# A change to a kernel

A Trainium2 kernel in raw Bass. Each change is traced through the code before it is run; then its result is given, and at the end why.

## The inputs

From the reference program:

~~~python
D_MODEL = 1024
BATCH = 1
SEQ = 1024
DEPTH = 2
DEC_BATCH = 1
DEC_SEQ = 64
PAST_LEN = 2048
CHUNK = 64
N_EVEN = (DEPTH + 1) // 2
N_ODD = DEPTH // 2
PLE_DIM = 256
D_A = D_MODEL // 2
CONV_W = 3
H_F = 8
HD_F = 64
D_F = H_F * HD_F
D_MIX = D_A + D_F
IN_COLS = 3 * D_A + 3 * D_F + H_F
IN_SPLITS = (D_A, 2 * D_A, 3 * D_A, 3 * D_A + D_F, 3 * D_A + 2 * D_F, 3 * D_A + 3 * D_F)
QBLK = 128
HD_R = 64
H_R = D_MODEL // HD_R
LORA_W = 64
LORA_A = 64
LORA_G = 128
D_FF = -(-8 * D_MODEL // (3 * 256)) * 256
NORM_EPS = 1e-6
GN_EPS = 64e-5
L2_EPS = 1e-12
NEG_INF = -1e30
RWKV_NAMES = ('r_mu', 'r_w_r', 'r_w_k', 'r_w_v', 'r_w_o', 'r_w0', 'r_w1', 'r_w2', 'r_a0', 'r_a1', 'r_a2',
              'r_g1', 'r_g2', 'r_k_k', 'r_k_a', 'r_r_k', 'r_ln_w', 'r_ln_b')
kernel_name = 'hybrid_conv_fox_rwkv7_stream_step'
~~~

The reference program's inputs, by name, type and shape:

~~~text
x_prompt: float32 [1, 1024, 1024]
x_sample: float32 [1, 64, 1024]
p_prompt: float32 [2, 1, 1024, 256]
p_sample: float32 [2, 1, 64, 256]
cache_k: float32 [1, 1, 2048, 8, 64]
cache_v: float32 [1, 1, 2048, 8, 64]
cache_logf: float32 [1, 1, 2048, 8]
state_conv: float32 [1, 1, 2, 512]
state_shift: float32 [1, 1, 1024]
state_wkv: float32 [1, 1, 16, 64, 64]
mix_norm_pre: float32 [2, 1024]
mix_norm_post: float32 [2, 1024]
ffn_norm_pre: float32 [2, 1024]
ffn_norm_post: float32 [2, 1024]
e_w_in: float32 [1, 1024, 3080]
e_b_f: float32 [1, 8]
e_conv_w: float32 [1, 3, 512]
e_w_out: float32 [1, 1024, 1024]
r_mu: float32 [1, 6, 1024]
r_w_r: float32 [1, 1024, 1024]
r_w_k: float32 [1, 1024, 1024]
r_w_v: float32 [1, 1024, 1024]
r_w_o: float32 [1, 1024, 1024]
r_w0: float32 [1, 1024]
r_w1: float32 [1, 1024, 64]
r_w2: float32 [1, 64, 1024]
r_a0: float32 [1, 1024]
r_a1: float32 [1, 1024, 64]
r_a2: float32 [1, 64, 1024]
r_g1: float32 [1, 1024, 128]
r_g2: float32 [1, 128, 1024]
r_k_k: float32 [1, 1024]
r_k_a: float32 [1, 1024]
r_r_k: float32 [1, 16, 64]
r_ln_w: float32 [1, 1024]
r_ln_b: float32 [1, 1024]
f_w_gate: float32 [2, 1024, 2816]
f_w_up: float32 [2, 1024, 2816]
f_w_down: float32 [2, 2816, 1024]
ple_norm: float32 [2, 1024]
ple_gate: float32 [2, 1024, 1024]
ple_proj: float32 [2, 256, 1024]
~~~

## The kernel

This version passes the check below. Parts that the changes do not touch are left out, as marked.

~~~python
from contextlib import ExitStack, contextmanager
import numpy as np
import concourse.bass as bass
from concourse import mybir
F32 = mybir.dt.float32
F32R = mybir.dt.float32r
BF16 = mybir.dt.bfloat16
U8 = mybir.dt.uint8
ALU = mybir.AluOpType
ACT = mybir.ActivationFunctionType
AX_X = mybir.AxisListType.X
P = 128
D = 1024
KT = D // P
# ... lines 15 to 18 left out
T = S0 + DEC
NCH = 3
CH = T // NCH
# ... lines 22 to 32 left out
C = 64
# ... lines 34 to 39 left out
SLOTS = 4
SLOT = HALF * P
WCOLS = KT * P
# ... lines 43 to 53 left out
MIXER = 2 * NF + 4 * KT + 2 * KT
CHUNKS = [3 * 8 + 5, 3 * 8 + 5 + MIXER + 6 + 4 * KT]
# ... lines 56 to 64 left out
NL = len(LEVELS) - 1
class Tally:
    def __init__(self, engine):
        self.engine, self.n, self.per, self.i = engine, {}, {}, None
    def val(self, name, off=0):
        base = self.n.get(name, 0) + off
        if self.per.get(name):
            return self.i * self.per[name] + base
        return base
    def some(self, name, off=0):
        return bool(self.per.get(name)) or self.n.get(name, 0) + off > 0
    def up(self, name, k=1):
        self.n[name] = self.n.get(name, 0) + k
        return self.val(name)
    @contextmanager
    def loop(self, times, **per):
        before = dict(self.n)
# ... lines 82 to 89 left out
    def unit(self):
        s = self.n.get("mm_done", 0) % 2
        return s, self.up("mm_done"), self.up(f"read{s}")
    def skip(self, units):
        for _ in range(units):
            self.unit()
    def chunk(self):
        slot = self.n.get("chunk", 0) % SLOTS
        self.up("chunk")
        return slot, self.up(f"w{slot}", 16)
    def skip_chunks(self, chunks):
        for _ in range(chunks):
            self.chunk()
def build_trunk(nc, I, O, stop=99):
    ctx = ExitStack()
    with ctx:
        def sb(name, shape, dt=F32):
            return ctx.enter_context(nc.sbuf_tensor(name, shape, dt))
        def sem(name):
            return ctx.enter_context(nc.semaphore(name))
        def scratch(name, shape):
            return nc.dram_tensor(name, shape, F32, kind="Internal").ap()
        with ExitStack() as rounded:
            Hr, Ar, Br, Wr, TMr, DWr = (rounded.enter_context(nc.sbuf_tensor(n, shape, F32R)) for n, shape in (
# ... lines 114 to 117 left out
        B = sb("B", [P, NF, T])
        W = sb("W", [P, SLOTS, WCOLS])
# ... lines 120 to 134 left out
        ps = ctx.enter_context(nc.psum_tensor("ps", [P, 8, 512], F32))
        Af = A[:, :, :].rearrange("p a n -> p (a n)")
        Bf = B[:, :, :].rearrange("p a n -> p (a n)")
        Tf = TM[:, :, :].rearrange("p a n -> p (a n)")
        Brf = Br[:, :, :].rearrange("p a n -> p (a n)")
        UPPER = {"first": (Br[:, NF - 1, 0:KT * P], TMr[:, 3, 0:KT * P]),
# ... lines 141 to 146 stand in the diff
            m = t.n.get("wh", 0)
            t.up("wh")
            return UPPER[t.stage][m % 2]
        def enter(t, stage):
            t.stage, t.n["wh"] = stage, 0
        WV = KT * DA
        wv, wvl, wvh = Bf[:, 8 * T:8 * T + WV], Brf[:, 8 * T:8 * T + WV], Brf[:, 12 * T:12 * T + WV]
        Hf = H[:, :, :].rearrange("p a n -> p (a n)")
# ... lines 155 to 160 stand in the diff
        EXP = [Tf[:, SEQ * j:SEQ * j + SEQ].rearrange("p (h n) -> p h n", h=2) for j in range(3)]
        EXPS = [Tf[:, SEQ * j:SEQ * j + 512].rearrange("p (a h n) -> p a h n", a=4, h=2) for j in range(3)]
        CKT = Bf[:, o_ + 32:o_ + 32 + 8 * (8 + NBLK)].rearrange("p (k h) -> p k h", h=HF)
        zcol = Bf[:, o_ + 240:o_ + 241]
        MB = [Hf[:, SEQ * f:SEQ * f + SEQ].rearrange("p (h n) -> p h n", h=2) for f in range(2)]
        MBS = [Hf[:, 512 * b:512 * b + P] for b in range(2)]
# ... lines 167 to 174 left out
        HEAD = [slice(0, C), slice(C, P)]
        Lb = [{n: B[:, 4 * u + j, :] for j, n in enumerate("rkwa")} for u in range(2)]
# ... lines 177 to 181 left out
        def part(cols):
# ... lines 183 to 189 left out
        for _ in range(2):
# ... lines 191 to 217 left out
        def c3(ap):
            return ap.rearrange("p (c n) -> p c n", c=NCH)
        def pset(s):
            return ps[:, NCH * s:NCH * s + NCH, 0:CH]
        d_cum = scratch("d_cum", [HF, SEQ])
        d_cums = scratch("d_cums", [HF, NALL])
        d_x = {n: scratch(f"d_{n}", [NPAIR, P, T]) for n in
               ("w", "a", "g", "r", "k", "sum")}
        d_h = scratch("d_h", [P, KT, T])
        d_y = scratch("d_y", [P, KT, T])
        d_bk = scratch("d_bk", [NPAIR, P, (NCHUNK + 1) * P])
# ... lines 229 to 243 stand in the diff
        block = ctx.enter_context(nc.Block())
        @block.sync
        def _(sp):
            t = Tally(sp)
            def chunk(src, n, rows=P):
                w = t.n.get("chunk", 0)
                slot = w % SLOTS
                t.up("chunk")
                if t.some("chunk", -3):
                    sp.wait_ge(S["w_used"], t.val("chunk", -3))
                sp.dma_start(W[0:rows, slot, 0:n], src).then_inc(S[f"w{slot}"], 16)
            for dst, src in ((cst[:, :], I["cst"]), (vec[:, :, :], I["vecs"]), (convw[:, :, :], I["convw"]),
                             (convs[:, :, :], I["convs"]), (bf[:, :], I["bf"]), (TM[:, 3, 0:len(LEVELS) * C], I["lvl"])):
                sp.dma_start(dst, src).then_inc(S["setup"], 16)
            for j in range(KT):
                sp.dma_start(H[:, j, :], I["x"][:, j, :]).then_inc(S["x_in"], 16)
            sp.dma_start(Bf[:, 8 * T:8 * T + KT * 512], I["wv"]).then_inc(S["wv_in"], 16)
            for j in range(2 * NA):
                chunk(I["wqk"][j], KT * P)
            chunk(I["wf"], KT * HF)
            for j in range(3 * NA):
                chunk(I["wconv"][j], KT * P)
            with t.loop(2, chunk=4) as i:
                for j in range(4):
                    chunk(I["wout"][bass.ds(i * 4 + j, 1)].rearrange("a p n -> (a p) n"), KT * P)
            def channel_mixer(l):
                for half in range(2):
                    with t.loop(HALF // 2, chunk=4) as i:
                        for j in range(4):
                            chunk(I["wgu"][l, bass.ds(i * 4 + (2 * HALF * half + j), 1)].rearrange("a p n -> (a p) n"), KT * P)
                    for j in range(2):
                        chunk(I["wgu"][l, 2 * HALF * (half + 1) - 2 + j], KT * P)
                    with t.loop(KT // 2, chunk=4) as i:
                        for j in range(2):
                            w2 = I["wdown"][l, bass.ds(i * 4 + (2 * j + half), 1)].rearrange("a p n -> (a p) n")
                            chunk(w2[:, 0:DOWN[0] * P], DOWN[0] * P)
                            chunk(w2[:, DOWN[0] * P:HALF * P], DOWN[1] * P)
                t.up("p_in", 16)
                sp.wait_ge(S["normed"], KT * (5 * l + 3) + 1)
                sp.dma_start(B[:, 0:NP_, :], I["p"][l]).then_inc(S["p_in"], 16)
                with t.loop(KT // 2, chunk=4) as i:
                    for j in range(2):
                        chunk(I["wpg"][l, bass.ds(i * 2 + j, 1)].rearrange("a p n -> (a p) n"), KT * P)
                        chunk(I["wpp"][l, bass.ds(i * 2 + j, 1)].rearrange("a p n -> (a p) n"), NP_ * P)
# ... lines 288 to 298 stand in the diff
                    chunk(I["wrkv"][bass.ds(i * 4 + j, 1)].rearrange("a p n -> (a p) n"), KT * P)
            with t.loop(2, chunk=4) as i:
                for j in range(4):
                    chunk(I["wo"][bass.ds(i * 4 + j, 1)].rearrange("a p n -> (a p) n"), KT * P)
            channel_mixer(1)
        @block.tensor
        def _(pe):
            t = Tally(pe)
            def first_use(ins):
                ins.then_inc(S["w_used"], 1)
            def unit(chunks, xs, cols=P, rows=P, ws=None):
                s, mm, rd = t.unit()
                pe.wait_ge(S[f"read{s}"], t.val(f"read{s}", -1))
                n, total = 0, sum(chunks)
                for count in chunks:
                    w = t.n.get("chunk", 0)
                    slot = w % SLOTS
                    t.up("chunk")
                    t.up("w_used")
                    pe.wait_ge(S[f"w{slot}"], t.up(f"w{slot}", 16))
                    for j in range(count):
                        for c in range(NCH):
                            ins = nc.tensor.matmul(
                                ps[0:cols, NCH * s + c, 0:CH], W[0:rows, slot, j * cols:(j + 1) * cols],
                                xs[n][0:rows, c * CH:(c + 1) * CH], start=(n == 0), stop=(n == total - 1))
                            if j == 0 and c == 0:
                                first_use(ins)
                        n += 1
                ins.then_inc(S["mm_done"], 1)
            def split_unit(xh, xl, cols=P, arriving=False, chunks=(KT,), mids=False):
# ... lines 329 to 331 left out
                for count in chunks:
                    slot, _ = t.chunk()
                    t.up("w_used")
                    pe.wait_ge(S["wl_ready"], t.up("wl_ready"))
                    wh, wl = wh_of(t), Wr[:, slot, 0:KT * P]
                    for j in range(count):
# ... lines 338 to 340 left out
                        if mids:
                            pe.wait_ge(S["mid_split"], t.up("mid_split"))
# ... lines 343 to 553 left out
            pe.wait_ge(S["o_read"], halves(2 * NA))
# ... lines 555 to 558 left out
            def channel_mixer():
# ... lines 560 to 565 left out
                for half in range(2):
# ... lines 567 to 577 left out
                    with t.loop(KT // 2 - 1, chunk=4, w_used=4, wl_ready=4, wh=4, mm_done=2, read0=1, read1=1,
# ... lines 579 to 581 left out
                enter(t, "mixer")
                norm()
                t.up("normed", KT)
                norm_direct()
                t.up("normed", KT)
                xh = [Br[:, NP_ + j, :] for j in range(KT)]
                for j in range(2):
                    split_unit(xh, xl, arriving=(j == 0))
                    if j == 0:
                        pe.wait_ge(S["p_in"], t.up("p_in", 16))
                    unit([NP_], [B[:, 0, :], B[:, 1, :]])
                with t.loop(KT // 2 - 1, chunk=4, w_used=4, wl_ready=2, wh=2, mm_done=4, read0=2, read1=2,
                            w0=16, w1=16, w2=16, w3=16):
                    for j in range(2):
                        split_unit(xh, xl)
                        unit([NP_], [B[:, 0, :], B[:, 1, :]])
            channel_mixer()
            if stop < 2:
                return
# ... lines 601 to 628 stand in the diff
            for n in range(2):
                t.up("xn_ready", KT)
                split_units(KT, xh, xlow[(n + 1) % 2])
            t.up("xn_ready", KT)
            enter(t, "value")
            pe.wait_ge(S["xl_ready"], t.up("xl_ready", KT))
            with t.loop(2, mm_done=12, read0=6, read1=6, key_sq=4, rk_ready=4, chunk=4, w_used=4, w0=16, w1=16, w2=16, w3=16,
                        wl_ready=4, wh=4):
                for u in range(4):
                    pe.wait_ge(S["key_sq"], t.up("key_sq"))
                    sums(k("pair"), TM[:, 1, :])
                    split_unit(xh, xlow[1])
                    pe.wait_ge(S["rk_ready"], t.up("rk_ready"))
# ... lines 642 to 644 left out
            def heads(g):
                return [(4 * g + a, a, h, slice(C * h, C * h + C)) for a in range(4) for h in range(2)]
# ... lines 647 to 649 left out
            def gram(c, g):
                if g == 0:
                    await_("z_dup")
                    pe.wait_ge(S["tok_read"], t.val("tok_read"))
                else:
                    pe.wait_ge(S["g_ready"], t.val("g_done"))
# ... lines 656 to 660 left out
                ins.then_inc(S["g_done"], 1)
                t.up("g_done")
            def turn_n(c, g):
                await_("g_ready")
                pe.wait_ge(S["n_ready"], t.val("n_done"))
                pe.wait_ge(S["oo_read"], t.val("oo_read", 1))
# ... lines 667 to 672 left out
                ins.then_inc(S["n_done"], 1)
            def token_major(c, g):
                pe.wait_ge(S["tok_read"], t.val("tok_read"))
                pe.wait_ge(S["g_ready"], t.val("g_done"))
# ... lines 677 to 682 left out
                ins.then_inc(S["tok_done"], 1)
                t.up("tok_read", 2)
            def y(c, l, g):
                await_("m_first" if l == 0 else "m_ready")
                if l == 0:
                    await_("n_ready")
                    if c:
                        await_("m_ready")
# ... lines 691 to 693 left out
                ins.then_inc(S["y_done"], 1)
            def z(l, g):
                await_("mt_ready")
                await_("y_ready")
# ... lines 698 to 700 left out
                ins.then_inc(S["z_done"], 1)
            def pu(g, a, r):
                return ps[r, PU_BANK + g, C * a:C * a + C]
            def from_state(c, g):
                await_("c_in")
# ... lines 706 to 741 left out
            def chunk(c, prepare=True):
                n = c + 1
                y(n, 0, 0)
                turn_n(n, 1)
                from_state(c, 0)
                y(n, 0, 1)
                z(0, 0)
                from_state(c, 1)
                z(0, 1)
                y(n, 1, 0)
                solve(c, 0)
                y(n, 1, 1)
                z(1, 0)
                solve(c, 1)
                token_major(n, 0)
                z(1, 1)
                y(n, 2, 0)
                outputs(c, 0)
                y(n, 2, 1)
                z(2, 0)
                to_state(c, 0)
                token_major(n, 1)
                z(2, 1)
                y(n, 3, 0)
                outputs(c, 1)
                y(n, 3, 1)
                z(3, 0)
                if prepare:
                    gram(c + 2, 0)
                z(3, 1)
                y(n, 4, 0)
                to_state(c, 1)
                y(n, 4, 1)
                z(4, 0)
                if prepare:
                    gram(c + 2, 1)
                z(4, 1)
                if prepare:
                    turn_n(c + 2, 0)
# ... lines 781 to 799 left out
            with t.loop(3, z_dup=4, g_done=8, g_ready=8, tok_read=16, n_done=8, m_first=8, m_ready=8 * NL, n_ready=8, mt_ready=8 * NL,
                        y_ready=8 * NL, c_in=8, a_ready=8, u_ready=8, oo_read=8):
# ... lines 802 to 831 left out
        def _(act):
# ... lines 833 to 904 left out
                        act.wait_ge(S["x_ready"], 2 * groups(p - 1, len(COLS) if f else FIRST_HALF[1]))
                    nc.scalar.activation(MB[f], ps[:, 0:2, :], ACT.Copy).then_inc(S["mb_read"], 1)
                else:
                    act.wait_ge(S["x_ready"], 2 * (groups(p - 1) if p > NA else groups(p - 1, FIRST_HALF[1])))
# ... lines 909 to 923 left out
                act.wait_ge(S["v_done"], groups(p, last) + 1)
# ... lines 925 to 961 left out
            def channel_mixer(l):
# ... lines 963 to 978 left out
                for half in range(2):
# ... lines 980 to 986 left out
                    if half == 0:
                        for j in range(KT):
                            s, mm, rd = t.unit()
                            act.wait_ge(S["mm_done"], mm)
                            if j < 2:
                                act.wait_ge(S["mid_split"], t.val("mid_ready"))
                            else:
                                act.wait_ge(S[f"y_out{j % 2}"], t.val(f"y_out{j % 2}"))
                            nc.scalar.activation(c3(TM[:, j % 2, :]), pset(s), ACT.Copy).then_inc(S[f"read{s}"], 1)
                            t.up(f"y_out{j % 2}", 16)
                act.wait_ge(S["mid_split"], t.val("mid_ready"))
# ... lines 998 to 1005 left out
                with t.loop(KT // 2, mm_done=4, read0=2, read1=2, h_ready=2) as i:
                    for j in range(2):
                        s, mm, rd = t.unit()
                        act.wait_ge(S["mm_done"], mm)
                        act.wait_ge(S["h_ready"], t.val("h_ready", -1))
                        nc.scalar.activation(c3(TM[:, j, :]), pset(s), ACT.Sigmoid).then_inc(S[f"read{s}"], 1)
                        t.up("h_ready")
                        t.skip(1)
            act.wait_ge(S["o_read"], halves(2 * NA))
# ... lines 1015 to 1019 left out
            act.wait_ge(S["h_ready"], t.val("h_ready"))
# ... lines 1021 to 1023 left out
            act.wait_ge(S["dve_p"], t.up("dve_p"))
            def mix(n, k0=0, k1=KT):
                for kt in range(k0, k1):
                    j = t.n.get("xn_tmp", 0) % 2
                    if t.some("xn_tmp", -1):
                        act.wait_ge(S["xn_ready"], t.val("xn_tmp", -1))
                    nc.scalar.activation(TM[:, j, :], A[:, kt, :], ACT.Copy,
                                         scale=mub[:, n, kt:kt + 1]).then_inc(S["xn_tmp"], 1)
                    t.up("xn_tmp")
            def stage_first(func, bias):
                for n in range(KT):
# ... lines 1035 to 1040 left out
                    nc.scalar.activation(c3(B[:, 18 + j, :]), pset(s), func,
                                         bias=v1(bias, n)).then_inc(S[f"read{s}"], 1)
            def stage(func=ACT.Copy, bias=None):
                with t.loop(2, mm_done=4, read0=2, read1=2, xs0=16, xs1=16, xs2=16, xs3=16) as i:
                    for j in range(4):
# ... lines 1046 to 1050 left out
                        nc.scalar.activation(c3(B[:, 18 + j, :]), pset(s), func, **kw).then_inc(S[f"read{s}"], 1)
            def staged(n, bufs):
# ... lines 1053 to 1056 left out
                t.up(f"xs{j}", 16)
                nc.scalar.activation(c3(B[:, 18 + j, :]), pset(s), ACT.Copy).then_inc(S[f"read{s}"], 1)
            def upper_mixed(b, kt):
                act.wait_ge(S["xn_ready"], t.val("xn_tmp", kt + 1 - KT))
                nc.scalar.activation(Hr[:, kt, :], B[:, 8 * b + kt, :], ACT.Copy).then_inc(S["xh_ready"], 1)
            def hidden(slot, rows, func):
# ... lines 1063 to 1079 stand in the diff
                upper_mixed(1, n)
            mix(2)
            for n in range(KT):
                staged(n, 2)
            for n in range(KT):
                upper_mixed(0, n)
            for n in range(KT):
                if n < 2:
                    mix(3, 4 * n, 4 * n + 4)
                staged(n, 2)
# ... lines 1090 to 1092 left out
            act.wait_ge(S["xn_ready"], t.val("xn_tmp"))
            with t.loop(2, l_in0=2 * 64, l_in1=2 * 64, act_p=16, dve_p=8, mm_done=12, read0=6, read1=6, key_scaled=4,
                        key_sq=4, key_max=4, key_log=4, xs0=64, xs1=64) as i:
                for u in range(4):
                    pair, key, L = i * 4 + u, key2[u % 2], Lb[u % 2]
                    act.wait_ge(S[f"l_in{u % 2}"], t.up(f"l_in{u % 2}", 64))
                    nc.scalar.activation(key, L["k"], ACT.Copy,
                                         scale=vec[:, V["kk"], bass.ds(pair, 1)]).then_inc(S["key_scaled"], 1)
                    act.wait_ge(S["key_scaled"], t.up("key_scaled"))
                    nc.scalar.activation(TM[:, 1, :], key, ACT.Square).then_inc(S["key_sq"], 1)
                    t.up("key_sq")
                    nc.scalar.activation(L["w"], L["w"], ACT.Copy, scale=-DECAY).then_inc(S["act_p"], 1)
# ... lines 1105 to 1110 left out
                    act.wait_ge(S["dve_p"], t.up("dve_p"))
                    nc.scalar.activation(expL, cumL, ACT.Exp).then_inc(S["act_p"], 1)
                    nc.scalar.activation(expnL, cumL, ACT.Exp, scale=-1.0).then_inc(S["act_p"], 1)
                    act.wait_ge(S["act_p"], t.up("act_p"))
# ... lines 1115 to 1118 left out
                    act.wait_ge(S["dve_p"], t.up("dve_p"))
                    nc.scalar.activation(L["w"], L["w"], ACT.Exp).then_inc(S["act_p"], 1)
# ... lines 1121 to 1125 left out
                    nc.scalar.activation(c3(B[:, 18 + u % 2, :]), pset(s), ACT.Copy).then_inc(S[f"read{s}"], 1)
                    s, mm, rd = t.unit()
                    act.wait_ge(S["mm_done"], mm)
                    nc.scalar.activation(c3(TM[:, 2, :]), pset(s), ACT.Copy).then_inc(S[f"read{s}"], 1)
            def half_of(bank, o):
                return ps[:, bank, o:o + 256].rearrange("p (a n) -> p a n", a=4)
            def take_y(g):
                act.wait_ge(S["y_done"], t.up("y_done"))
                nc.scalar.activation(Y[:, 4 * g:4 * g + 4, :], half_of(g, 0), ACT.Copy).then_inc(S["y_ready"], 1)
            def turned_n(c, g):
                act.wait_ge(S["n_done"], t.up("n_done"))
                nc.scalar.activation(AB[c % 2][:, 4 * g:4 * g + 4, :], half_of(OUT_BANK, 256 * g), ACT.Copy).then_inc(S["n_ready"], 1)
            def token_major(c, g):
                act.wait_ge(S["tok_done"], t.up("tok_done"))
                for h in range(2):
                    nc.scalar.activation(BKUV[c % 2][:, 4 * g:4 * g + 4, :, C * h:C * h + C],
                                         ps[:, PREP_BANK + h, :].rearrange("p (a j n) -> p a j n", a=4, j=2),
                                         ACT.Copy).then_inc(S["tok_read"], 1)
            def from_state(g):
                act.wait_ge(S["a_done"], t.up("a_done"))
                nc.scalar.activation(P1[:, 4 * g:4 * g + 4, :], half_of(PU_BANK + g, 0), ACT.Copy).then_inc(S["a_ready"], 1)
            def solved(c, g):
                act.wait_ge(S["u_done"], t.up("u_done"))
# ... lines 1149 to 1151 left out
                ins.then_inc(S["u_ready"], 1)
            def outputs(g, at):
                act.wait_ge(S["oo_done"], t.up("oo_done"))
                cols = slice(at, at + C) if isinstance(at, int) else bass.ds(at, C)
                nc.scalar.activation(A[:, 4 * g:4 * g + 4, cols], half_of(OUT_BANK, 256 * g), ACT.Copy).then_inc(S["oo_read"], 1)
            def chunk(c, at, prepare=True):
                n = c + 1
                take_y(0)
                turned_n(n, 1)
                from_state(0)
                take_y(1)
                from_state(1)
                take_y(0)
                solved(c, 0)
                take_y(1)
                solved(c, 1)
                token_major(n, 0)
                take_y(0)
                outputs(0, at)
                take_y(1)
                token_major(n, 1)
                take_y(0)
                outputs(1, at)
                take_y(1)
                take_y(0)
                take_y(1)
                if prepare:
                    turned_n(c + 2, 0)
            act.wait_ge(S["st_ready"], 1)
            act.sem_inc(S["oo_read"], 1)
# ... lines 1182 to 1224 left out
        def _(dve):
# ... lines 1226 to 1255 left out
            def split_chunk(off=0, n=KT * P):
                slot, landed = t.chunk()
# ... lines 1258 to 1262 left out
                w, wh = W[:, slot, 0:n], wh_of(t)[:, 0:n]
                step(nc.vector.tensor_copy(wh, w))
                nc.vector.tensor_tensor(Wr[:, slot, 0:n], w, wh, ALU.subtract).then_inc(S["wl_ready"], 1)
# ... lines 1266 to 1297 left out
                    nc.vector.tensor_tensor(H[:, j, :], H[:, j, :], A[:, j, :], ALU.add).then_inc(S["h_ready"], 1)
# ... lines 1299 to 1312 left out
            nc.vector.tensor_tensor(wvl, wv, wvh, ALU.subtract).then_inc(S["wv_ready"], 1)
# ... lines 1314 to 1335 left out
            nc.vector.tensor_scalar(full, full, -8.0, None, ALU.mult).then_inc(S["cum_ready"], 1)
# ... lines 1337 to 1364 left out
                nc.vector.tensor_copy(TM[:, 1, S0 - PAD:S0], convs[:, c, :]).then_inc(S["tm_free"], 1)
# ... lines 1366 to 1411 left out
                    dve.wait_ge(S["x_add"], g - groups(NA) + 1)
# ... lines 1413 to 1445 left out
            def channel_mixer(l):
# ... lines 1447 to 1452 left out
                def mid_tile(i, j, at, last=False):
# ... lines 1454 to 1463 left out
                    nc.vector.tensor_tensor(c3(TM[:, j, :]), pset(s), c3(TM[:, j, :]), ALU.mult).then_inc(S[f"read{s}"], 1)
                    dve.wait_ge(S[f"read{s}"], rd)
                    dve.sem_inc(S["mid_ready"], 1)
                    dve.wait_ge(S["mid_hi"], t.up("mid_hi"))
                    hi, lo = (Br[:, HALF * o + at, :] if i is None else
                              Br[:, bass.ds(i * 2 + (HALF * o + at), 1), :].rearrange("p a n -> p (a n)") for o in range(2))
                    nc.vector.tensor_tensor(lo, TM[:, j, :], hi, ALU.subtract).then_inc(S["mid_split"], 1)
                for half in range(2):
# ... lines 1472 to 1474 left out
                    with t.loop(HALF // 2 - 1, mm_done=4, read0=2, read1=2, chunk=4, w0=16, w1=16, w2=16, w3=16, wl_ready=4,
                                wh=4, dve_step=4, mid_hi=2) as i:
# ... lines 1477 to 1480 left out
                    for m in range(KT):
# ... lines 1482 to 1488 left out
                        if half:
                            dve.wait_ge(S["mm_done"], mm)
                            if m == 0:
                                dve.wait_ge(S["y_in"], t.up("y_in", 16 * KT))
                            nc.vector.tensor_tensor(c3(A[:, m, :]), pset(s), c3(A[:, m, :]), ALU.add).then_inc(S[f"read{s}"], 1)
# ... lines 1494 to 1500 left out
                def ple_tiles(i, last):
                    for j in range(2):
# ... lines 1503 to 1509 left out
                        nc.vector.tensor_tensor(c3(TM[:, j, :]), pset(s), c3(TM[:, j, :]), ALU.mult).then_inc(S[f"read{s}"], 1)
                        dve.wait_ge(S[f"read{s}"], rd)
                        h = H[:, KT - 2 + j, :] if last else H[:, bass.ds(i * 2 + j, 1), :].rearrange("p a n -> p (a n)")
                        nc.vector.tensor_tensor(h, h, TM[:, j, :], ALU.add).then_inc(S["h_ready"], 1)
                        t.up("h_ready")
                with t.loop(KT // 2 - 1, mm_done=4, read0=2, read1=2, h_ready=2, chunk=4, w0=16, w1=16, w2=16, w3=16,
                            wl_ready=2, wh=2, dve_step=2) as i:
# ... lines 1517 to 1522 left out
            dve.wait_ge(S["normed"], t.val("normed"))
            for g, c in enumerate((S0 - PAD - 1, T - 1)):
                ins = nc.vector.tensor_copy(last[:, g, :], A[:, :, c:c + 1].rearrange("p a n -> p (a n)"))
            ins.then_inc(S["shift_in"], 1)
            nc.vector.memset(A[:, :, P0 - 1:P0], 0.0)
# ... lines 1528 to 1534 stand in the diff
                if order >= 2 and k0 == 0:
                    dve.wait_ge(S["mm_done"], read_by[order - 2])
                for kt in range(k0, k1):
                    j = t.n.get("xn_tmp", 0) % 2
                    dve.wait_ge(S["xn_tmp"], t.up("xn_tmp"))
                    stt(B[:, 8 * (order % 2) + kt, 1:T], A[:, kt, 0:T - 1], vec[:, V["mu0"] + n, kt:kt + 1], TM[:, j, 1:T],
                        ALU.mult, ALU.add).then_inc(S["xn_ready"], 1)
                    t.up("xn_ready")
            def lower_mixed(b):
                for kt in range(KT):
                    dve.wait_ge(S["xh_ready"], t.up("xh_ready"))
                    nc.vector.tensor_tensor(Br[:, 8 * b + kt, :], B[:, 8 * b + kt, :], Hr[:, kt, :],
                                            ALU.subtract).then_inc(S["xl_ready"], 1)
                    t.up("xl_ready")
            def split_weights(done):
                slot, landed = t.chunk()
                if done:
                    dve.wait_ge(S["mm_done"], done)
                dve.wait_ge(S[f"w{slot}"], landed)
                w, wh = W[:, slot, 0:KT * P], wh_of(t)
                step(nc.vector.tensor_copy(wh, w))
# ... lines 1556 to 1570 stand in the diff
            lower_mixed(0)
            split_weights(mm0 + 27 + KT)
            dve.wait_ge(S["mm_done"], read_by[3])
            step(nc.vector.memset(B[:, 8:16, 0:1], 0.0))
            mix(5, 3, 0, 4)
            split_weights(mm0 + 27 + KT + 1)
            mix(5, 3, 4, 8)
            for m in range(KT + 3, 2 * KT):
                split_weights(mm0 + 27 + m - 1)
            enter(t, "value")
            dve.wait_ge(S["xs2"], 96)
            dve.wait_ge(S["xs3"], 96)
            lower_mixed(1)
            t.skip(43)
            dve.wait_ge(S["mm_done"], read_by[4])
# ... lines 1586 to 1593 left out
            with t.loop(2, l_in0=2 * 64, l_in1=2 * 64, act_p=16, dve_p=8, mm_done=12, read0=6, read1=6, dve_step=16,
                        key_rn=4, key_scaled=4, rk_ready=4, rn_used=4, pair_stored=4, sum_stored=4, pair_done=4,
                        chunk=4, w0=16, w1=16, w2=16, w3=16, wl_ready=4, wh=4) as i:
                for u in range(4):
                    pair, key, L = i * 4 + u, key2[u % 2], Lb[u % 2]
                    dve.wait_ge(S[f"l_in{u % 2}"], t.up(f"l_in{u % 2}", 64))
# ... lines 1600 to 1605 left out
                    stt(TM[:, 2, :], L["r"], vec[:, V["rk"], bass.ds(pair, 1)], L["k"], ALU.mult,
                        ALU.mult).then_inc(S["rk_ready"], 1)
# ... lines 1608 to 1614 left out
                    dve.wait_ge(S["act_p"], t.up("act_p"))
                    nc.vector.tensor_tensor_scan(cumL, reset, L["w"], 0.0, ALU.mult, ALU.add).then_inc(S["dve_p"], 1)
                    dve.wait_ge(S["dve_p"], t.up("dve_p"))
                    nc.vector.tensor_tensor(L["w"], cumL, L["w"], ALU.subtract).then_inc(S["dve_p"], 1)
# ... lines 1619 to 1624 left out
                    dve.wait_ge(S["act_p"], t.up("act_p"))
                    for dst, x, y in zip(chunks(ar_out, o=C), tokens(L["r"]), tokens(expL)):
                        nc.vector.tensor_tensor(dst, x, y, ALU.mult)
                    dve.wait_ge(S["act_p"], t.up("act_p"))
# ... lines 1629 to 1632 left out
                    dve.wait_ge(S["act_p"], t.up("act_p"))
# ... lines 1634 to 1649 left out
                dve.sem_inc(S["c_in"], 1)
# ... lines 1651 to 1690 left out
                nc.vector.tensor_tensor(st, half_of(PU_BANK + g, 0), st, ALU.add).then_inc(S["st_read"], 1)
# ... lines 1692 to 1694 left out
            def chunk(c, at, prepare=True):
                n, m = c + 1, c + 2
                turn_first(n, 0)
                turn_first(n, 1)
                for l in range(2):
                    take_z(n, l, 0)
                    take_z(n, l, 1)
                take_z(n, 2, 0)
                new_state(at, 0)
                take_z(n, 2, 1)
                take_z(n, 3, 0)
                if prepare:
                    first_m(m, 0)
                take_z(n, 3, 1)
                if prepare:
                    masked(m, 0, 0)
                new_state(at, 1)
                if prepare:
                    masked(m, 0, 1)
                take_z(n, 4, 0)
                if prepare:
                    first_m(m, 1)
                    masked(m, 1, 0)
                    masked(m, 1, 1)
                take_z(n, 4, 1)
# ... lines 1720 to 1764 left out
                nc.vector.tensor_tensor(out, dev, gate, ALU.mult).then_inc(S["gn_ready"], 1)
# ... lines 1766 to 1768 left out
        def _(pool):
# ... lines 1770 to 1798 left out
            pool.wait_ge(S["out_done"], t.val("out_done"))
            pool.sem_inc(S["logf_out"], 1)
            for c in range(NA):
                pool.wait_ge(S["tm_free"], t.up("tm_free"))
# ... lines 1803 to 1807 left out
            def sample_cache(i):
                pool.dma_start(CK[i], I["ck"][:, i, :]).then_inc(S[f"kv_in{i % 3}"], 16)
                pool.dma_start(CV[i], I["cv"][:, :, i * P:i * P + P]).then_inc(S[f"kv_in{i % 3}"], 16)
            for i in range(1, NA):
                pool.wait_ge(S["bias_in0"], 32 * i)
                bias(i)
            pool.dma_start(cumk, d_cums).then_inc(S["cumk_in"], 16)
            sample_cache(2)
            nc.gpsimd.memset(QN, 0.0).then_inc(S["pool_step"], 1)
# ... lines 1817 to 1819 left out
            pool.wait_ge(S["pool_step"], t.up("pool_step"))
            for h, r in enumerate(HEAD):
                ins = nc.gpsimd.tensor_copy(QN[r, :, r], B[r, 0:NA, S0:T])
            ins.then_inc(S["qn_ready"], 1)
            for i in range(2):
                pool.wait_ge(S["s_read"], pieces(2 * i + 2))
                sample_cache(i)
            pool.wait_ge(S["v_done"], groups(NA + 1))
            sample_cache(3)
            pool.wait_ge(S["v_done"], groups(2 * NA))
            pool.dma_start(H[:, :, :], I["x"]).then_inc(S["h_in"], 16)
            def lend_h(l):
                for j in range(KT):
                    pool.wait_ge(S["h_ready"], 24 * l + j + 1)
# ... lines 1834 to 1844 left out
                for j in range(KT):
                    pool.dma_start(A[:, j, :], d_y[:, j, :]).then_inc(S["y_in"], 16)
# ... lines 1847 to 1849 left out
            def finish_y():
                pool.wait_ge(S["h_ready"], 48)
                pool.sem_inc(S["held"], 1)
                store(O["y"], H[:, :, :])
                pool.wait_ge(S["out_done"], t.val("out_done"))
            lend_h(0)
            if stop < 2:
                pool.wait_ge(S["h_ready"], 24)
                pool.sem_inc(S["held"], 1)
                store(O["y"], H[:, :, :])
                pool.wait_ge(S["out_done"], t.val("out_done"))
                return
            pool.wait_ge(S["h_ready"], 24)
            pool.dma_start(d_h, H[:, :, :]).then_inc(S["hs_out"], 16)
# ... lines 1864 to 1867 left out
            def keep(name):
                with t.loop(2, mm_done=4, read0=2, read1=2, xs0=16, xs1=16, xs2=16, xs3=16) as i:
                    for j in range(4):
                        s, mm, rd = t.unit()
                        pool.wait_ge(S[f"read{s}"], rd)
                        pool.sem_inc(S["held"], 1)
# ... lines 1874 to 1881 stand in the diff
                    for j in range(2):
                        s, mm, rd = t.unit()
                        pool.wait_ge(S[f"read{s}"], rd)
                        pool.sem_inc(S["held"], 1)
                        pool.dma_start(d_x[name][bass.ds(i * 2 + j, 1)].rearrange("a p n -> (a p) n"),
                                       B[:, 18 + j, :]).then_inc(S[f"xs{j}"], 16)
# ... lines 1888 to 1891 left out
            def load_pair(i):
                for n in "rkwa":
                    pool.dma_start(Lb[i % 2][n], d_x[n][i]).then_inc(S[f"l_in{i % 2}"], 16)
# ... lines 1895 to 1898 left out
            for i in range(NPAIR):
                t.skip(1)
# ... lines 1901 to 1920 left out
            pool.wait_ge(S["st_ready"], 1)
            def load_chunk(c, at):
                for src, dst, n in ((d_bk, ZB[c % 2][:, :, 0:P], P), (d_ar, ZA[c % 4][:, :, C:C + P], P),
                                    (d_v, ZV[c % 2][:, :, C:P], C)):
                    cols = slice(at * n, at * n + n) if isinstance(at, int) else bass.ds(at * n, n)
                    pool.dma_start(dst, src.rearrange("a p n -> p a n")[:, :, cols]).then_inc(S[f"zi{c % 2}"], 16)
            def double_chunk(c):
# ... lines 1928 to 1930 left out
                nc.gpsimd.tensor_copy(ZA[c % 4][:, :, 0:C], ZA[c % 4][:, :, P:P + C]).then_inc(S["z_dup"], 1)
            def init_m(c):
                nc.gpsimd.tensor_copy(Ms[c % 2], k("ident2").rearrange("p (a n) -> p a n", a=1)
                                      .to_broadcast([P, NPAIR, C])).then_inc(S["m_init"], 1)
            def chunk(c, at, prepare=True, load=True):
                pool.wait_ge(S["u_done"], t.up("u_done", 2))
                pool.sem_inc(S["held"], 1)
                if prepare:
                    init_m(c + 2)
                pool.wait_ge(S["tok_done"], t.up("tok_done", 2))
                pool.sem_inc(S["held"], 1)
                if load:
                    load_chunk(c + 3, at + 3)
                    double_chunk(c + 3)
# ... lines 1945 to 1950 left out
            pool.wait_ge(S["tok_done"], t.up("tok_done", 2))
            load_chunk(2, 2)
            double_chunk(2)
            pool.wait_ge(S["hs_out"], 16)
            pool.dma_start(H[:, :, :], d_h).then_inc(S["hs_in"], 16)
# ... lines 1956 to 1969 left out
                    pool.sem_inc(S["state_out"], 1)
# ... lines 1971 to 1999 left out
def kernel(**inputs):
    import concourse.bacc as bacc
    from concourse.bass_utils import run_bass_kernel_spmd
    X = {n: np.asarray(a) for n, a in inputs.items()}
# ... lines 2004 to 2009 left out
    def tiles(w, cols=P):
# ... lines 2011 to 2019 left out
    rows = {"mu%d" % n: X["r_mu"][0, n] for n in range(6)}
# ... lines 2021 to 2026 left out
        rows[short] = X[name][0]
# ... lines 2028 to 2050 left out
        "lw1": tiles(X["r_w1"][0], C)[0], "lw2": X["r_w2"][0], "la1": tiles(X["r_a1"][0], C)[0], "la2": X["r_a2"][0],
# ... lines 2052 to 2059 left out
    feed, ins = {}, {}
# ... lines 2061 to 2063 left out
        ins[n] = nc.dram_tensor("in_" + n, a.shape, mybir.dt.from_np(a.dtype), kind="ExternalInput").ap()
# ... lines 2065 to 2088 left out
~~~

## The check

Each version is built for the chip and then run in the instruction-level simulator with its race detector on. The run must end, and the outputs must be finite and agree with the reference within bounds. A version can fail by a data race, a semaphore race, a deadlock, NaN or inf, wrong values, a read of memory that it has not written, or a refusal by the build. The simulator fills memory that was never written with NaN and refuses most reads of bytes that still belong to an earlier tile.

## Change 1, to the kernel above

~~~diff
--- before.py
+++ after.py
@@ -141,6 +141,7 @@
                  "out": (Br[:, 16, 0:KT * P], Br[:, 17, 0:KT * P]),
                  "mixer": (TMr[:, 2, 0:KT * P], TMr[:, 3, 0:KT * P]),
                  "down": (DWr[:, 0, :], DWr[:, 1, :]),
+                 "lora": (TMr[:, 2, 0:KT * P], TMr[:, 3, 0:KT * P]),
                  "rkv": (TMr[:, 2, 0:KT * P], TMr[:, 3, 0:KT * P]),
                  "value": (Br[:, 20, 0:KT * P], Br[:, 21, 0:KT * P])}
         def wh_of(t):
@@ -155,6 +156,8 @@
         BIAS = [Bf[:, 12 * T + SEQ * h:12 * T + SEQ * h + SEQ] if h < 2 else Af[:, SEQ * h:SEQ * h + SEQ] for h in range(HF)]
         full, cump = Bf[0:HF, 12 * T:12 * T + NALL], Bf[0:HF, 12 * T + NALL:12 * T + NALL + SEQ]
         DWf = DW[:, :, :].rearrange("p a n -> p (a n)")
+        LOW = slice(C, P)
+        TWIN = [Br[:, 17, :], DWr[:, :, :].rearrange("p a n -> p (a n)")[:, 0:T]]
         o_ = 16 * T + 9 * 512
         TOP = [[Bf[:, o_ + 16 * b + 8 * h:o_ + 16 * b + 8 * h + 8] for h in range(2)] for b in range(2)]
         QN = Af[:, HF * SEQ + 32:HF * SEQ + 32 + NA * P].rearrange("p (a n) -> p a n", a=NA)
@@ -229,15 +232,13 @@
         d_ar = scratch("d_ar", [NPAIR, P, (NCHUNK + 1) * P])
         d_v = scratch("d_v", [NPAIR, P, (NCHUNK + 1) * C])
         names = ["setup", "held", "x_in", "mm_done", "read0", "read1", "w_used", "wl_ready", "xh_ready", "xl_ready", "h_out", "h_in", "sq_ready", "sq_used", "rs_ready",
-                 "normed", "h_ready", "pe_step", "act_step", "dve_step", "pool_step", "out_done",
-                 "wv_in", "wv_ready", "v_ready", "tm_free", "ax_ready", "gate_ready", "p_in",
-                 "cum_ready", "cum_out", "cum_in", "lf_e", "logf_out", "ckt_done", "ckt_ready", "mb_done", "mb_read", "x_add", "x_ready", "v_done", "r_log", "r_ready", "qn_ready", "sel_ready", "cumk_in", "kv_in2", "kv_in3", "turn_done", "stage_in", "staged", "s_done", "s_read", "p_ready", "e_ready",
-                 "pt_done", "pt_read", "o_done", "o_read", "ot_done", "ot_read", "bias_in0", "bias_in1", "kv_in0", "kv_in1", "attn_pair",
-                 "xn_ready", "xn_tmp", "hs_out", "hs_in", "xs0", "xs1", "xs2", "xs3", "key_sq", "rk_ready", "gn_in", "dev_sq",
+                 "normed", "h_ready", "act_step", "dve_step", "pool_step", "out_done",
+                 "wv_in", "wv_ready", "tm_free", "ax_ready", "p_in",
+                 "cum_ready", "cum_out", "cum_in", "lf_e", "logf_out", "ckt_done", "ckt_ready", "mb_done", "mb_read", "x_add", "x_ready", "v_done", "r_log", "r_ready", "qn_ready", "cumk_in", "kv_in2", "kv_in3", "turn_done", "s_done", "s_read", "e_ready",
+                 "o_read", "bias_in0", "kv_in0", "kv_in1",                  "xn_ready", "xn_tmp", "twin_in0", "twin_in1", "twin_in2", "twin_in3", "hid_hi", "hid_ready", "hs_out", "hs_in", "xs0", "xs1", "xs2", "xs3", "key_sq", "rk_ready", "dev_sq",
                  "b_out", "key_scaled", "sum_out", "pair_done", "pair_stored", "sum_stored", "rn_used", "key_max", "key_log", "key_rn", "l_in0", "l_in1", "gn_in0", "gn_in1", "mean_in", "gn_used", "shift_in", "conv_out",
-                 "zi0", "zi1", "z_dup", "g_done", "g_ready", "m_init", "tok_done", "tok_read", "n_done", "n_ready", "mt_done", "mt_ready", "a_done", "a_ready", "u_done", "u_ready", "st_done", "oo_done", "oo_read", "st_read", "m_ready", "m0_ready", "y_done", "y_ready",
-                 "z_done", "t_done", "m_first", "c_done", "c_ready", "c_u", "c_st", "c_in", "chunk_done", "st_ready", "state_in", "state_out", "pa_done", "pb_done",
-                 "y_out0", "y_out1", "y_in", "y_used", "mid_ready", "mid_hi", "mid_split", "o_all", "l_in", "l_out", "dve_p", "act_p", "pool_p", "gn_ready"]
+                 "zi0", "zi1", "z_dup", "g_done", "g_ready", "m_init", "tok_done", "tok_read", "n_done", "n_ready", "mt_ready", "a_done", "a_ready", "u_done", "u_ready", "st_done", "oo_done", "oo_read", "st_read", "m_ready", "y_done", "y_ready",
+                 "z_done", "m_first", "c_in", "st_ready", "state_in", "state_out",                  "y_out0", "y_out1", "y_in", "mid_ready", "mid_hi", "mid_split", "dve_p", "act_p", "gn_ready"]
         S = {n: sem(n) for n in names}
         for j in range(SLOTS):
             S[f"w{j}"] = sem(f"w{j}")
@@ -288,11 +289,25 @@
             channel_mixer(0)
             if stop < 2:
                 return
-            chunk(I["lw1"], KT * C)
-            chunk(I["lw2"], D, C)
-            chunk(I["la1"], KT * C)
-            chunk(I["la2"], D, C)
+            def twin_columns(q, src):
+                slot = t.n.get("chunk", 0) % SLOTS
+                t.up("chunk")
+                sp.wait_ge(S["w_used"], t.val("chunk", -3))
+                dst = W[:, slot, 0:KT * P].rearrange("p (k h n) -> p k h n", h=2, n=C)
+                cols = src.rearrange("p (k n) -> p k n", n=C)
+                sp.dma_start(dst[:, :, 0, :], cols).then_inc(S[f"w{slot}"], 16)
+                sp.dma_start(dst[:, :, 1, :], cols).then_inc(S[f"twin_in{q}"], 16)
+            def twin_rows(q, src):
+                slot = t.n.get("chunk", 0) % SLOTS
+                t.up("chunk")
+                sp.wait_ge(S["w_used"], t.val("chunk", -3))
+                sp.dma_start(W[0:C, slot, 0:D], src).then_inc(S[f"w{slot}"], 16)
+                sp.dma_start(W[C:P, slot, 0:D], src).then_inc(S[f"twin_in{2 + q}"], 16)
+            twin_columns(0, I["lw1"])
+            twin_columns(1, I["la1"])
             chunk(I["lg1"], KT * P)
+            twin_rows(0, I["lw2"])
+            twin_rows(1, I["la2"])
             chunk(I["lg2"], D)
             with t.loop(3 * KT // 4, chunk=4) as i:
                 for j in range(4):
@@ -601,28 +616,61 @@
             norm_direct()
             t.up("normed", KT)
             X = [[B[:, 8 * b + j, :] for j in range(KT)] for b in range(2)]
-            def lora(b, first, rows, out):
-                pe.wait_ge(S["xn_ready"], t.up("xn_ready", KT))
-                unit([KT], X[b], cols=rows)
-                s = (t.n["mm_done"] - 1) % 2
-                pe.wait_ge(S[f"read{s}"], t.val(f"read{s}"))
-                w = t.n.get("chunk", 0)
-                slot = w % SLOTS
-                t.up("chunk")
+            def lora_in(b, twin):
+                s, mm, rd = t.unit()
+                pe.wait_ge(S[f"read{s}"], t.val(f"read{s}", -1))
+                slot, landed = t.chunk()
                 t.up("w_used")
-                pe.wait_ge(S[f"w{slot}"], t.up(f"w{slot}", 16))
+                pe.wait_ge(S[f"w{slot}"], landed)
+                if twin is not None:
+                    pe.wait_ge(S[f"twin_in{twin}"], 16)
+                for j in range(KT):
+                    pe.wait_ge(S["xn_ready"], t.up("xn_ready"))
+                    for c in range(NCH):
+                        ins = nc.tensor.matmul(ps[:, NCH * s + c, 0:CH], W[:, slot, j * P:(j + 1) * P],
+                                               X[b][j][:, c * CH:(c + 1) * CH], start=(j == 0), stop=(j == KT - 1))
+                        if j == 0 and c == 0:
+                            first_use(ins)
+                ins.then_inc(S["mm_done"], 1)
+            def lora_out(q):
+                slot, _ = t.chunk()
+                t.up("w_used")
+                pe.wait_ge(S["wl_ready"], t.up("wl_ready"))
+                pe.wait_ge(S["hid_ready"], q + 1)
+                wh, wl = wh_of(t), Wr[:, slot, 0:D]
+                for m in range(KT):
+                    s, mm, rd = t.unit()
+                    pe.wait_ge(S[f"read{s}"], t.val(f"read{s}", -1))
+                    for n, w in enumerate((wh, wl)):
+                        for c in range(NCH):
+                            ins = nc.tensor.matmul(ps[:, NCH * s + c, 0:CH], w[:, m * P:(m + 1) * P],
+                                                   TWIN[q][:, c * CH:(c + 1) * CH], start=(n == 0), stop=(n == 1))
+                            if m == 0 and n == 0 and c == 0:
+                                first_use(ins)
+                    ins.then_inc(S["mm_done"], 1)
+            def lora_gate(out, rd3):
+                slot, landed = t.chunk()
+                t.up("w_used")
+                pe.wait_ge(S[f"w{slot}"], landed)
+                pe.wait_ge(*rd3)
                 for m in range(KT):
                     s, mm, rd = t.unit()
                     pe.wait_ge(S[f"read{s}"], t.val(f"read{s}", -1))
                     for c in range(NCH):
-                        ins = nc.tensor.matmul(ps[:, NCH * s + c, 0:CH], W[0:rows, slot, m * P:(m + 1) * P],
-                                               out[0:rows, c * CH:(c + 1) * CH], start=True, stop=True)
+                        ins = nc.tensor.matmul(ps[:, NCH * s + c, 0:CH], W[:, slot, m * P:(m + 1) * P],
+                                               out[:, c * CH:(c + 1) * CH], start=True, stop=True)
                         if m == 0 and c == 0:
                             first_use(ins)
                     ins.then_inc(S["mm_done"], 1)
-            lora(0, 0, C, B[:, 16, :])
-            lora(1, 0, C, B[:, 17, :])
-            lora(0, 0, P, B[:, 16, :])
+            enter(t, "lora")
+            lora_in(0, 0)
+            lora_in(1, 1)
+            lora_in(0, None)
+            s3 = (t.n["mm_done"] - 1) % 2
+            gate_hidden = (S[f"read{s3}"], t.val(f"read{s3}"))
+            lora_out(0)
+            lora_out(1)
+            lora_gate(B[:, 16, :], gate_hidden)
             xh = [Hr[:, j, :] for j in range(KT)]
             xlow = [[Br[:, 8 * b + j, :] for j in range(KT)] for b in range(2)]
             enter(t, "rkv")
@@ -1063,17 +1111,26 @@
                 s, mm, rd = t.unit()
                 act.wait_ge(S["mm_done"], mm)
                 nc.scalar.activation(c3(B[:, slot, :])[0:rows], pset(s)[0:rows], func).then_inc(S[f"read{s}"], 1)
+            def twin_hidden(q, func):
+                if q:
+                    act.wait_ge(S["hid_ready"], q)
+                s, mm, rd = t.unit()
+                act.wait_ge(S["mm_done"], mm)
+                nc.scalar.activation(c3(B[:, 16, :]), pset(s), func).then_inc(S[f"read{s}"], 1)
+                act.wait_ge(S[f"read{s}"], rd)
+                nc.scalar.activation(TWIN[q], B[:, 16, :], ACT.Copy).then_inc(S["hid_hi"], 1)
             mix(1)
-            hidden(16, C, ACT.Tanh)
             mix(4)
+            twin_hidden(0, ACT.Tanh)
+            mix(5)
+            twin_hidden(1, ACT.Copy)
+            mix(0)
+            act.wait_ge(S["hid_ready"], 2)
+            hidden(16, P, ACT.Sigmoid)
             stage_first(ACT.Sigmoid, "w0")
             for j in range(4):
                 t.up(f"xs{j}", 16)
-            hidden(17, C, ACT.Copy)
-            mix(5)
             stage(ACT.Sigmoid, bias="a0")
-            hidden(16, P, ACT.Sigmoid)
-            mix(0)
             act.wait_ge(S["hs_out"], 16)
             for n in range(KT):
                 staged(n, 4)
@@ -1528,7 +1585,7 @@
             nc.vector.tensor_copy(A[:, :, S0 - 1:S0].rearrange("p a n -> p (a n)"), vec[:, V["shift"], :]).then_inc(S["dve_p"], 1)
             dve.wait_ge(S["dve_p"], t.up("dve_p"))
             mm0 = t.n["mm_done"]
-            read_by = [mm0 + 1, mm0 + 10, mm0 + 19, mm0 + 35, mm0 + 43, mm0 + 51]
+            read_by = [mm0 + 1, mm0 + 2, mm0 + 3, mm0 + 35, mm0 + 43, mm0 + 51]
             nc.vector.memset(B[:, 0:16, 0:1], 0.0).then_inc(S["dve_step"], 1)
             dve.wait_ge(S["dve_step"], t.up("dve_step"))
             def mix(order, n, k0=0, k1=KT):
@@ -1556,15 +1613,26 @@
                 nc.vector.tensor_tensor(Wr[:, slot, 0:KT * P], w, wh, ALU.subtract).then_inc(S["wl_ready"], 1)
                 t.up("wl_ready")
             t.n["chunk"] = t.n["w0"] = t.n["w1"] = t.n["w2"] = t.n["w3"] = 0
-            t.skip_chunks(CHUNKS[1] - 4 * KT)
-            enter(t, "rkv")
+            def lower_hidden(q):
+                dve.wait_ge(S["hid_hi"], q + 1)
+                nc.vector.tensor_tensor(TWIN[q][LOW], B[LOW, 16, :], TWIN[q][LOW], ALU.subtract).then_inc(S["hid_ready"], 1)
+            t.skip_chunks(CHUNKS[1] - 4 * KT - 3)
+            enter(t, "lora")
             mix(0, 1)
             mix(1, 4)
+            dve.wait_ge(S["twin_in2"], 16)
+            split_weights(0)
+            lower_hidden(0)
             mix(2, 5)
+            dve.wait_ge(S["twin_in3"], 16)
+            split_weights(0)
+            lower_hidden(1)
             mix(3, 0)
-            split_weights(0)
+            t.skip_chunks(1)
+            enter(t, "rkv")
+            split_weights(mm0 + 11)
             lower_mixed(1)
-            split_weights(0)
+            split_weights(mm0 + 19)
             mix(4, 2)
             for m in range(2, KT + 1):
                 split_weights(mm0 + 27 + m - 1)
@@ -1874,8 +1942,8 @@
                         pool.dma_start(d_x[name][bass.ds(i * 4 + j, 1)].rearrange("a p n -> (a p) n"),
                                        B[:, 18 + j, :]).then_inc(S[f"xs{j}"], 16)
                         t.up(f"xs{j}", 16)
+            t.skip(3)
             for name in "wag":
-                t.skip(1)
                 keep(name)
             for name in "rk":
                 with t.loop(4, mm_done=2, read0=1, read1=1, xs0=16, xs1=16) as i:
~~~

### Trace

1. Hunks, in order.
 - UPPER: new stage "lora" on TMr tiles 2 and 3.
 - Names: LOW = partitions 64–127. TWIN[0] = Br tile 17, TWIN[1] = the first T columns of DWr.
 - Semaphores: adds twin_in0..3, hid_hi, hid_ready; drops about 40 names.
 - SP: lw1/la1 columns and lw2/la2 rows are loaded twice. The chunk order becomes lw1, la1, lg1, lw2, la2, lg2.
 - PE: lora_in ×3, lora_out ×2 (F32R), lora_gate.
 - ACT: twin_hidden ×2, then the gate hidden, then the stages.
 - DVE: read_by, lower_hidden, two more weight splits, moved skips.
 - Pool: skip(3) before the keeps instead of skip(1) in each.

2. Removed names. The printed uses (`dve_p`, `act_p`, `pool_step`, `bias_in0`, `gn_in0` by suffix, `mt_ready`, `m_init`, `st_done`, `c_in`, `o_read`, `mid_hi`, `y_out`, `mb_read`, `x_ready`) all stay in the list. Uses in left-out lines cannot be checked. No printed line names a dropped semaphore.

3. Chunk numbering. Let base be the first lora chunk, c0..c5. PE takes c0, c1, c2 in lora_in, c3 and c4 in lora_out, c5 in lora_gate, which matches SP. On DVE the old skip `CHUNKS[1] - 4 * KT` ended at c6. With `- 3` it ends at c3, splits c3 and c4, `t.skip_chunks(1)` passes c5, and the next split is c6. The w0..w3 counts advance by 16 per chunk on every side, because the second copies count on twin_in instead. It closes.

4. Slot reuse. For chunk w, SP waits `w_used >= w - 2`. That is the completed first matmul of chunk w-3, so chunk w-4's matmuls have completed: the Trainium skill's tensor engine page has matmuls start and complete in program order. c3 needs c0's first use; c4 needs c1's; c6 needs c3's; c7 needs c4's. Is a second copy ever unwaited before use? c0 and c1: `pe.wait_ge(S[f"twin_in{twin}"], 16)`. c3 and c4: DVE waits twin_in2/twin_in3 at 16 before the split, and PE waits wl_ready. Each of these semaphores has one DMA. Closed.

5. Shapes. `dst` is [P, 8, 2, 64], so tile k has lw1's 64 columns twice, filling 1024 columns exactly. Output rows 64–127 of the hidden unit therefore repeat rows 0–63. lw2 is [64, 1024], written to rows 0–63 and 64–127. With TWIN rows 0–63 as the rounded value and rows 64–127 as the remainder, a K=128 product gives w·(hi+lo), and the second pass adds wl·(hi+lo). start on n=0 and stop on n=1 accumulate within one unit in three banks, one group per bank. The values are right.

6. xn_ready. Each lora_in raises the PE count by 8, one at a time: 8, 16, 24, as before. Orders 0, 1, 2 are mixes 1, 4, 5 on both ACT and DVE. Order 2 overwrites B[0:8] after mm0+1 (unit 0). Order 3 overwrites B[8:16] after mm0+2 (unit 1). Order 4 waits mm0+3 (unit 2, the gate input). Those are exactly the readers. Order 5 still names a unit past 27, and the total 3 + 24 = 27 is unchanged.

7. B tile 16 has three tenants. ACT writes the tanh, waits `read{s}`, copies to TWIN[0], and raises hid_hi to 1. DVE waits hid_hi 1, computes B[LOW,16] - TWIN[0][LOW], and raises hid_ready to 1. ACT's second write waits hid_ready >= 1; the third waits 2. Does the third tenant survive until lora_gate? Later stages write tiles 18 upward, and lora_gate waits the read of unit 2, captured just after that unit's count. Closed.

8. TWIN[q]. ACT writes all 128 rows and T columns, since c3 covers NCH·CH = T. DVE then rewrites rows 64–127 in place. Both inputs and the output start at partition 64, so one quadrant, and no VectorE quadrant hazard arises. PE waits hid_ready q+1. Tile 17 held the old second hidden, so that space was free. DWr holds the "down" weights, last read in the first mixer, before `normed`. Its size is on a left-out line, but "down" puts DOWN-sized weights in each half: HALF is 11, so the larger part is at least 6 tiles and two halves are at least 1536 columns, above T (about 1.09K). Whether another name borrows DW here is on left-out lines; none printed does.

9. TM tiles 2 and 3. The first lora split carries `done` 0. Is an earlier reader left? The mixer's split units used them; DVE waited for later units and `normed`. mix uses tiles 0 and 1 only. Then "rkv" resets wh to tile 2: `split_weights(mm0+11)` waits for units 0–10, the end of lora_out(0) (units 3–10). Tile 3 waits mm0+19, the end of lora_out(1) (units 11–18). The old zero at the first of these two splits would have raced; the new constants are exact. Then mm0+28 frees tile 2 from unit 27.

10. Deadlock walk.
 - ACT does mix 1, mix 4, then waits for unit 0. PE needs order 0 and c0. DVE does orders 0 and 1, then c3, which lands after c0's first use.
 - DVE lower_hidden(0) waits hid_hi 1, which ACT raises without DVE. ACT's mix 5 then pairs with DVE's order 2.
 - DVE splits c4 (c1's first use needs order 1 only) and waits hid_hi 2. ACT raises it after mix 5, with unit 1 done and hid_ready at 1.
 - ACT mix 0 pairs with order 3; hid_ready 2 is already raised by then. Unit 2 needs order 2 and unit 0's read, both met.
 - PE unit 3 needs unit 1's read and unit 4 needs unit 2's read, with no loop back.
 - DVE then stops at mm0+11 and mm0+19, while PE's units 3–18 need the c3 and c4 splits, `hid_ready`, ACT reads and Pool's xs increments. In between, lower_mixed(1) waits on ACT's upper_mixed, which follows units of lora_gate; of the chunks that unit stream needs c5 only, landed after c2's first use. No cycle.

11. Counts on ACT and Pool. Units 3–10 are w, 11–18 a, 19–26 g on ACT; Pool skips 3, then keeps w, a, g, the same. The a stage moves from unit 10 to 11, so its slot parity flips, but `unit()` derives the slot from the count and each loop trip adds 4. wl_ready and wh are taken in the same order by PE and DVE, with both calling `enter` before c3 and before c6.

12. Operand types. lora_out multiplies F32R by F32R, all written through F32R names (wh, Wr, TWIN). The gate multiplies F32 by F32. All operands are SBUF to PSUM with 128 rows. Legal as printed.

13. Weighing. No fault is found on printed lines. The riskiest new access is the early reuse of TM tiles 2/3 across "lora" and "rkv", closed by `split_weights(mm0 + 11)` and `split_weights(mm0 + 19)`; next is tile 16, closed by the hid_ready waits. What remains unseen is a dropped semaphore still in use or another borrower of DW. The forecast is a pass.

Verdict before the run: it passes the check (chance of passing: 84 in 100).

### Result

The version passed the check. It also gave the right result on a Trainium2 chip.

## Why change 1 passed

A near version failed with a semaphore race:

~~~text
SemaphoreRace: PE (I-6529) waits for semaphore $168 twin_in >= 16, which can be met by SP (I-394) (incremented it to 16) and also by SP (I-397) (incremented it to 32): on hardware the wait may pass after either.
~~~

From that version to this one:

~~~diff
--- before.py
+++ after.py
@@ -233,13 +233,11 @@
         d_v = scratch("d_v", [NPAIR, P, (NCHUNK + 1) * C])
         names = ["setup", "held", "x_in", "mm_done", "read0", "read1", "w_used", "wl_ready", "xh_ready", "xl_ready", "h_out", "h_in", "sq_ready", "sq_used", "rs_ready",
-                 "normed", "h_ready", "pe_step", "act_step", "dve_step", "pool_step", "out_done",
-                 "wv_in", "wv_ready", "v_ready", "tm_free", "ax_ready", "gate_ready", "p_in",
-                 "cum_ready", "cum_out", "cum_in", "lf_e", "logf_out", "ckt_done", "ckt_ready", "mb_done", "mb_read", "x_add", "x_ready", "v_done", "r_log", "r_ready", "qn_ready", "sel_ready", "cumk_in", "kv_in2", "kv_in3", "turn_done", "stage_in", "staged", "s_done", "s_read", "p_ready", "e_ready",
-                 "pt_done", "pt_read", "o_done", "o_read", "ot_done", "ot_read", "bias_in0", "bias_in1", "kv_in0", "kv_in1", "attn_pair",
-                 "xn_ready", "xn_tmp", "twin_in", "hid_raw", "hid_hi", "hid_ready", "hs_out", "hs_in", "xs0", "xs1", "xs2", "xs3", "key_sq", "rk_ready", "gn_in", "dev_sq",
+                 "normed", "h_ready", "act_step", "dve_step", "pool_step", "out_done",
+                 "wv_in", "wv_ready", "tm_free", "ax_ready", "p_in",
+                 "cum_ready", "cum_out", "cum_in", "lf_e", "logf_out", "ckt_done", "ckt_ready", "mb_done", "mb_read", "x_add", "x_ready", "v_done", "r_log", "r_ready", "qn_ready", "cumk_in", "kv_in2", "kv_in3", "turn_done", "s_done", "s_read", "e_ready",
+                 "o_read", "bias_in0", "kv_in0", "kv_in1",                  "xn_ready", "xn_tmp", "twin_in0", "twin_in1", "twin_in2", "twin_in3", "hid_hi", "hid_ready", "hs_out", "hs_in", "xs0", "xs1", "xs2", "xs3", "key_sq", "rk_ready", "dev_sq",
                  "b_out", "key_scaled", "sum_out", "pair_done", "pair_stored", "sum_stored", "rn_used", "key_max", "key_log", "key_rn", "l_in0", "l_in1", "gn_in0", "gn_in1", "mean_in", "gn_used", "shift_in", "conv_out",
-                 "zi0", "zi1", "z_dup", "g_done", "g_ready", "m_init", "tok_done", "tok_read", "n_done", "n_ready", "mt_done", "mt_ready", "a_done", "a_ready", "u_done", "u_ready", "st_done", "oo_done", "oo_read", "st_read", "m_ready", "m0_ready", "y_done", "y_ready",
-                 "z_done", "t_done", "m_first", "c_done", "c_ready", "c_u", "c_st", "c_in", "chunk_done", "st_ready", "state_in", "state_out", "pa_done", "pb_done",
-                 "y_out0", "y_out1", "y_in", "y_used", "mid_ready", "mid_hi", "mid_split", "o_all", "l_in", "l_out", "dve_p", "act_p", "pool_p", "gn_ready"]
+                 "zi0", "zi1", "z_dup", "g_done", "g_ready", "m_init", "tok_done", "tok_read", "n_done", "n_ready", "mt_ready", "a_done", "a_ready", "u_done", "u_ready", "st_done", "oo_done", "oo_read", "st_read", "m_ready", "y_done", "y_ready",
+                 "z_done", "m_first", "c_in", "st_ready", "state_in", "state_out",                  "y_out0", "y_out1", "y_in", "mid_ready", "mid_hi", "mid_split", "dve_p", "act_p", "gn_ready"]
         S = {n: sem(n) for n in names}
         for j in range(SLOTS):
@@ -292,5 +290,5 @@
             if stop < 2:
                 return
-            def twin_columns(src):
+            def twin_columns(q, src):
                 slot = t.n.get("chunk", 0) % SLOTS
                 t.up("chunk")
@@ -299,16 +297,16 @@
                 cols = src.rearrange("p (k n) -> p k n", n=C)
                 sp.dma_start(dst[:, :, 0, :], cols).then_inc(S[f"w{slot}"], 16)
-                sp.dma_start(dst[:, :, 1, :], cols).then_inc(S["twin_in"], 16)
-            def twin_rows(src):
+                sp.dma_start(dst[:, :, 1, :], cols).then_inc(S[f"twin_in{q}"], 16)
+            def twin_rows(q, src):
                 slot = t.n.get("chunk", 0) % SLOTS
                 t.up("chunk")
                 sp.wait_ge(S["w_used"], t.val("chunk", -3))
                 sp.dma_start(W[0:C, slot, 0:D], src).then_inc(S[f"w{slot}"], 16)
-                sp.dma_start(W[C:P, slot, 0:D], src).then_inc(S["twin_in"], 16)
-            twin_columns(I["lw1"])
-            twin_columns(I["la1"])
+                sp.dma_start(W[C:P, slot, 0:D], src).then_inc(S[f"twin_in{2 + q}"], 16)
+            twin_columns(0, I["lw1"])
+            twin_columns(1, I["la1"])
             chunk(I["lg1"], KT * P)
-            twin_rows(I["lw2"])
-            twin_rows(I["la2"])
+            twin_rows(0, I["lw2"])
+            twin_rows(1, I["la2"])
             chunk(I["lg2"], D)
             with t.loop(3 * KT // 4, chunk=4) as i:
@@ -625,6 +623,6 @@
                 t.up("w_used")
                 pe.wait_ge(S[f"w{slot}"], landed)
-                if twin:
-                    pe.wait_ge(S["twin_in"], 16 * twin)
+                if twin is not None:
+                    pe.wait_ge(S[f"twin_in{twin}"], 16)
                 for j in range(KT):
                     pe.wait_ge(S["xn_ready"], t.up("xn_ready"))
@@ -666,7 +664,7 @@
                     ins.then_inc(S["mm_done"], 1)
             enter(t, "lora")
-            lora_in(0, 1)
-            lora_in(1, 2)
             lora_in(0, 0)
+            lora_in(1, 1)
+            lora_in(0, None)
             s3 = (t.n["mm_done"] - 1) % 2
             gate_hidden = (S[f"read{s3}"], t.val(f"read{s3}"))
@@ -1623,9 +1621,9 @@
             mix(0, 1)
             mix(1, 4)
-            dve.wait_ge(S["twin_in"], 48)
+            dve.wait_ge(S["twin_in2"], 16)
             split_weights(0)
             lower_hidden(0)
             mix(2, 5)
-            dve.wait_ge(S["twin_in"], 64)
+            dve.wait_ge(S["twin_in3"], 16)
             split_weights(0)
             lower_hidden(1)
~~~

The change could most easily have broken at the second copies of the lora weights. Each of those four DMAs raises its own semaphore from 0 to 16: `twin_columns` increments `S[f"twin_in{q}"]`, and `twin_rows` increments `S[f"twin_in{2 + q}"]`. PE waits on `S[f"twin_in{twin}"]` at 16 for lw1 and la1. DVE waits on `twin_in2` and `twin_in3` at 16 before splitting lw2 and la2. Only one increment can meet each wait.

In the near version all four shared `twin_in`, with waits at 16, 32, 48 and 64. Its message names PE's wait for `twin_in` >= 16, which can be met by SP I-394 (to 16) and by I-397 (to 32). Those are likely the second copies of lw1 and la1. SP waits only on `w_used` before each, so nothing makes it wait for the first copy before issuing the next.

The deciding rule comes from the message. The Trainium skill's DMA page agrees: two DMAs in flight on one semaphore can fill the count before the first has fully landed, hence one semaphore per in-flight slot. There PE could read half-filled columns (inferred). The passing version ran correctly on a chip.

The trace in hindsight. The forecast was right. Step 4 decided it: each twin semaphore has one DMA, and a consumer waits for it.

- Step 1: "drops about 40 names" is false; 30 are dropped.
- Step 2: `gn_in0` and `st_done` are not printed uses; on the printed lines they stand only in the names list.
- Step 8: "none printed does" is false. `DWf = DW[:, :, :].rearrange("p a n -> p (a n)")` is printed beside TWIN. Its uses are left out.

Step 13 ranked the TM tiles 2 and 3 reuse riskiest. Its closure at `mm0 + 11` and `mm0 + 19` holds, but the near version failed at the twin copies.

Steps 2 and 8 left doubts on left-out lines. The pass settles for the checked run that no dropped semaphore is needed and that no other use of DW collides.

To carry over. When a change adds DMAs that may be in flight together and are awaited one by one (not by one wait for their total), check that each awaited load has its own semaphore, or that the next is issued only after the earlier wait has passed or the earlier load has completed.
